# A change to a kernel

A Trainium2 kernel in raw Bass. Each change is traced through the code before it is run; then its result is given, and at the end why.

## The inputs

From the reference program:

~~~python
D_MODEL = 1024
BATCH = 1
SEQ = 512
DEPTH = 1
GRID_W = 64
PLE_DIM = 256
ATT_HEADS = 8
ATT_KV_HEADS = 2
HEAD_DIM = 128
Q_BLOCK = 128
ROPE_THETA = 10000.0
DN_HEADS = 8
DN_DK = 128
DN_DV = 128
CONV_K = 5
CHUNK = 64
EPS = 1e-6
ATT_W = ATT_HEADS * HEAD_DIM
KV_W = ATT_KV_HEADS * HEAD_DIM
DN_KW = DN_HEADS * DN_DK
DN_VW = DN_HEADS * DN_DV
IN_SIZES = (ATT_W, KV_W, KV_W, ATT_W,
            DN_KW, DN_KW, DN_VW, 2 * DN_HEADS, 2 * DN_HEADS, DN_VW,
            D_MODEL, D_MODEL)
IN_W = ATT_W + 2 * KV_W + ATT_W + 2 * DN_KW + DN_VW + 4 * DN_HEADS + DN_VW + 2 * D_MODEL
CTX_LEN = 256
GLA_HEADS = 4
GLA_DK = 64
GLA_DV = 128
GLA_WIDTH = GLA_HEADS * GLA_DV
GATE_RANK = 16
GATE_NORMALIZER = 16.0
POOL_WINDOWS = (2, 4, 8, 16)
POOL_GROUP = 128
POOL_WIDTH = POOL_GROUP * len(POOL_WINDOWS)
MIX_WIDTH = GLA_WIDTH + POOL_WIDTH
Q_COLS = GLA_HEADS * GLA_DK
K_COLS = GLA_HEADS * GLA_DK
V_COLS = GLA_WIDTH
G_COLS = GLA_WIDTH
A_COLS = 2 * GATE_RANK
OFF_K = Q_COLS
def setup_inputs(seed=0):
    out = dict(first_inputs(seed))
    for name, value in second_inputs(seed + 1).items():
        if name != "x":
            out[name + "_2"] = value
    return out
def setup_inputs(seed=0):
    import zlib
    import numpy as np
    out = dict(_drawn_inputs(seed))
    spreads = {}
    factors = {'q_norm': 7.639,
     'k_norm': 8.0,
     'ple_norm': 3.0,
     'norm1_g_2': 3.633,
     'b_decay_2': 3.991,
     'gla_norm_g_2': 23.201,
     'pool_scale_2': 15.747,
     'dn_norm': 5.037,
     'norm_post': 3.817,
     'norm2_g_2': 8.0}
    for name, (base, spread) in spreads.items():
        noise = np.random.default_rng([zlib.crc32(name.encode()), seed]).standard_normal(out[name].shape)
        drawn = base * np.exp(spread * noise) if base else spread * noise
        out[name] = __import__('jax').numpy.asarray(drawn.astype(out[name].dtype))
    for name, factor in factors.items():
        out[name] = (out[name] * factor).astype(out[name].dtype)
    return out
~~~

## The kernel

This version passes the check below. Parts that the changes do not touch are left out, as marked.

~~~python
import itertools
from contextlib import ExitStack
import numpy as np
import concourse.bass as bass
from concourse import mybir
F32 = mybir.dt.float32
U32 = mybir.dt.uint32
ALU = mybir.AluOpType
ACT = mybir.ActivationFunctionType
AXX = mybir.AxisListType.X
P = 128
SEQ, DM = 512, 1024
NT = SEQ // P
KC = DM // P
# ... lines 15 to 24 left out
H2, DK2, DV2 = 4, 64, 128
# ... lines 26 to 37 left out
WC = 256
CK = 64
NCK = SEQ // CK
C_ID, C_ONE, C_EPS = 0, 128, 256
C_SEL = C_EPS + 4
# ... lines 43 to 62 left out
    same = p // CH2 == f // CH2
# ... lines 64 to 176 left out
        self.i, self.per, self.at = None, {}, None
# ... lines 178 to 182 left out
    def did(self, ins, sem=None, also=()):
        sem = self.chain if sem is None else sem
        ins.then_inc(sem, 1)
        self.raised[sem] = self.raised.get(sem, 0) + 1
        self.eng.wait_ge(sem, self.value(self.raised, sem))
        for s in also:
            self.raise_(s)
# ... lines 190 to 196 left out
    def need(self, sem, n=1):
        self.followed[sem] = self.followed.get(sem, 0) + n
        self.eng.wait_ge(sem, self.value(self.followed, sem))
    def enter(self, i, raised, followed):
        self.i = i
        self.per = {}
# ... lines 203 to 208 left out
        self.at = (dict(self.raised), dict(self.followed))
    def done(self):
        self.i, self.per = None, {}
    def leave(self, turns):
        for table, before in ((self.raised, self.at[0]), (self.followed, self.at[1])):
# ... lines 214 to 217 left out
        self.i, self.per = None, {}
def build(nc, a, out, dumps):
    ctx = ExitStack()
    with ctx:
        def sb(name, *shape):
            return ctx.enter_context(nc.sbuf_tensor(name, [P, *shape], F32))
        def sem(name):
            return ctx.enter_context(nc.semaphore(name))
        const = sb("const", C_N)
        ident = const[:, C_ID:C_ID + P]
        ones = const[:, C_ONE:C_ONE + P]
        tri = [const[:, C_TA:C_TA + P], const[:, C_TB:C_TB + P]]
        same = const[:, C_SAME:C_SAME + P]
# ... lines 231 to 236 left out
        one = const[:, C_EPS + 2:C_EPS + 3]
        spare = const[:, C_EPS + 3:C_EPS + 4]
        fold = const[:, C_SEL:C_SEL + 32]
# ... lines 240 to 246 left out
        ss = small[:, 0:64]
# ... lines 248 to 263 left out
        top = [0]
        def at(off, *shape):
            n = int(np.prod(shape))
            assert off + n <= ARENA, (off, n)
            top[0] = off + n
            v = arena[:, off:off + n]
            if len(shape) == 1:
                return v
            names = "abcde"[:len(shape)]
            return v.rearrange(f"p ({' '.join(names)}) -> p {' '.join(names)}",
                               **{k: s for k, s in zip(names[1:], shape[1:])})
        K = 256
# ... lines 276 to 293 left out
        top[0] = B + 76 * K
# ... lines 295 to 325 left out
        top[0] = D + 16 * K
# ... lines 327 to 368 left out
        rowv = at(B + 80 * K, DM)
        rowv2 = at(top[0], DM)
        tmpB = at(top[0], 2, SEQ)
        junk = at(top[0], DM)
        xn = at(B + 16 * K, NT, DM)
# ... lines 374 to 376 left out
        g2T = at(B + 8 * K, H2, SEQ)
        catT = at(B + 16 * K, KC, SEQ)
# ... lines 379 to 385 left out
        la_at = top[0] = top[0] + DM
        la = at(top[0], NT + NTC, 512)
        G = top[0]
        pm = at(G, 2, NT, SEQ)
        pmT = at(top[0], 2, SEQ)
        top[0] = G + 2048
        kst_at = top[0]
        kst = at(top[0], NT + NTC, 512)
        sq4 = at(top[0], H2, SEQ)
        top[0] -= H2 * SEQ
# ... lines 396 to 403 left out
        scm01, scm23 = at(G, 4, SEQ), at(B + 66 * K, 4, SEQ)
        scm = [scm01[:, n] for n in range(4)] + [scm23[:, n] for n in range(4)]
# ... lines 406 to 410 left out
        zab = at(24 * K, 4, 512)
        rr = zab[:, 0]
        zabs = [zab[:, n] for n in range(4)] + [at(B + 16 * K, 2, 512)[:, n] for n in range(2)]
        x3 = x1
        x3n = at(B, NT, DM)
        h3T = h2T
        rowf = at(B + 16 * K, DM)
        rowg = at(B + 20 * K, DM)
        xg = at(B + 24 * K, 2, DM)
# ... lines 420 to 434 left out
        assert top[0] <= 24 * K
        lshift = at(ARENA - NG - NE, NG + NE)
        xe = at(24 * K, 2, KC, P)
        yb = at(0, 2, DM)
# ... lines 439 to 442 left out
        wout01 = at(top[0], 2, 2, DM)
# ... lines 444 to 446 left out
        ewt = at(top[0], NT, 2)
        slot_f = at(top[0], NT, 2)
        tmax = at(top[0], 16)
        turns_u = at(top[0], 2).bitcast(U32)
        index = at(top[0], ROUNDS * NP + 4).bitcast(U32)
        y_index = at(top[0], ROUNDS * NP).bitcast(U32)
# ... lines 453 to 459 stand in the diff
        win = [win01[:, 0], win01[:, 1], wslot01[:, :, :].rearrange("p a (c n) -> p (a c) n", n=2 * DE),
               at(Y, KC, 2 * DE), at(B, KC, 2 * DE), at(B + 32 * K, KC, 2 * DE)]
        top[0] = Y + KC * 2 * DE
        wout = [wout01[:, 0], wout01[:, 1], at(top[0], 2, DM), at(top[0], 2, DM)]
        assert top[0] <= after_ygat
        top[0] = after_ygat
# ... lines 466 to 468 left out
        wout += [at(top[0], 2, DM), at(16 * K, 2, DM)]
        dummy = const[:, 0:DM]
        wout_early = {(0, 0): gtrow[:, :], (0, 1): const[:, C_HEAD:C_HEAD + DM]}
# ... lines 472 to 484 left out
        def end_banks(t):
            return (psv, psv, pss, pss)[t][:, 2 * (t % 2):2 * (t % 2) + 2, :]
        def scratch(name, *shape):
            return nc.dram_tensor(name, list(shape), F32, kind="Internal").ap()
        xn_dram = scratch("xn_dram", SEQ + 1, DM)
        mix_dram = scratch("mix_dram", P * KC * SEQ)
        y_dram = scratch("y_dram", 2 * SEQ + 1, DM)
        x3_dram = scratch("x3_dram", SEQ, DM)
        gs_dram = scratch("gs_dram", 2, DM)
        psv = ctx.enter_context(nc.psum_tensor("psv", [P, 4, 512], F32))
        pss = ctx.enter_context(nc.psum_tensor("pss", [P, 4, 512], F32))
        names = """chain_v chain_s chain_p phase full_v free_v full_s free_s ld_const ld_vecs ld_rope
# ... lines 497 to 502 left out
            sprev_ready sc_ready o2_ready sq2_ready rt2_ready cat_ready x3_raw x3_ready h3_ready lg_ready
            lexp_ready ld_out half_win win_used wout_used ld_gs yb_ready hidT_ready sil_ready hid_ready out_ready picked_ready icol_ready rows_saved first_ready
# ... lines 505 to 531 left out
        slot_of, before, turn_of, last = [], [], [], {}
# ... lines 533 to 543 left out
        at_key = {key: n for n, (key, _, _, _) in enumerate(weights)}
        def slot_view(n):
            _, _, kc, m = weights[n]
# ... lines 547 to 555 left out
        assert FREED == 4 * HALF
# ... lines 557 to 580 left out
                steps.append(("ada_rows", i))
            if i in (5, 19):
                steps.append(("ada_turn", i))
        S_ATT = 2 + 1 + 8 + 4 + 8
        V_TURN = 9 + NT + 1 + 2
        score_job = {}
        for what, i in steps:
            if what == "scores":
                score_job[i] = S_ATT + len(score_job) + sum(w in ("head", "ada_rows", "ada_turn", "gate")
                                                            for w, _ in steps[:steps.index((what, i))])
        S_MOE = 2
        KK_AT = {8: (0, 1), 9: (2, 3)}
        V_CONV = V_TURN + NH * NT + 12
        V_ON = V_CONV + 24 + 3 + (NCK - 1) * 10 + 2
        SEVEN = [("qkv", 0), ("qkv", 2), ("qkv", 4),
                 ("ga", 0), ("ga", 2), ("bra", 0), ("bra", 2),
                 ("dz", 0), ("dz", 2), ("gd", 0), ("gd", 2), ("brd", 0), ("brd", 2),
                 ("wo", 0), ("wo", 2), ("pleg", 0), ("pleg", 2),
                 ("kv2", 0), ("vp2", 0), ("g2", 0), ("qp2", 0)]
        V_ATT = V_TURN + NH * NT
        SEVEN_JOB = [2, 5, 8, V_ATT, V_ATT + 3, V_ATT + 6, V_ATT + 9, V_ON, V_ON + 3, V_ON + 14, V_ON + 17, V_ON + 20, V_ON + 23,
# ... lines 602 to 628 left out
        def chunk(q, x):
            c = NCK - 1 - q if x else q
            return slice(c * CK, (c + 1) * CK)
        HX = [slice(0, CK), slice(CK, P)]
        def off_block(g, x):
            lower = x == g
            i, j = (32, 0) if lower else (0, 32)
            return slice(x * CK + i, x * CK + i + 32), slice(x * CK + j, x * CK + j + 32), j, i
# ... lines 637 to 642 left out
        def spread(v, n=P):
            return v.unsqueeze(2).broadcast_to([P, v.shape[1], n])
        def over(v, m):
            return v.unsqueeze(1).broadcast_to([P, m, v.shape[1]])
        def by4(v):
            return v.rearrange("p (h n) -> p h n", h=4)
        S_NORM = 219
# ... lines 650 to 657 left out
        def state_at(d, m2, n):
            if n < 4:
                return swork[:, n % 2, d, m2, :]
# ... lines 661 to 663 left out
            return sprev[:, d, m2, 2 * t + u, :]
        def scale_rows(eng, L, V, g):
            for x in range(2):
                o = inv_N[HX[x], g, :, :]
                b = inv_b[HX[x], g, :]
                rows_ = b.unsqueeze(2).broadcast_to([CK, 32, 32]) if x == g else b.unsqueeze(1).broadcast_to([CK, 32, 32])
# ... lines 670 to 674 left out
        def eliminate(L, V, g, j):
            m, w = 31 - j, j + 1
            t = inv_p[g][:, 0:m * w].rearrange("p (i c) -> p i c", c=w)
            L.did(V.tensor_tensor(t, inv_N[:, g, j + 1:32, j:j + 1].broadcast_to([P, m, w]),
# ... lines 679 to 689 left out
        def _(pe):
            L = Lane(pe, None)
            jobs = {"v": 0, "s": 0}
# ... lines 693 to 695 left out
            def bank(r):
                n = jobs[r]
                if n >= 4:
                    pe.wait_ge(s["free_" + r], n - 3)
                jobs[r] += 1
                return banks[r][:, n % 4, :]
# ... lines 702 to 780 left out
            def turn_chunks(v):
# ... lines 782 to 785 left out
                m.then_inc(s["full_s"], 1)
# ... lines 787 to 790 left out
            def ada_rows():
# ... lines 792 to 797 left out
                m.then_inc(s["full_s"], 1)
                used("s", ("ada", ada[0]), ("ada", ada[0] + 1))
                ada[0] += 2
            def ada_turn():
# ... lines 802 to 806 left out
                m.then_inc(s["full_s"], 1)
# ... lines 808 to 815 left out
            m.then_inc(s["full_s"], 1)
# ... lines 817 to 820 left out
            m.then_inc(s["full_s"], 1)
# ... lines 822 to 835 left out
            strips(bank("s"), w, hT, SEQ).then_inc(s["full_s"], 1)
# ... lines 837 to 866 left out
            for what, i in steps:
                h, t = divmod(i, NT)
                if what == "scores":
                    mm(bank("s"), qkT[:, h, t * P:(t + 1) * P], qkT[:, NH + h // (NH // NKV), :], start=True,
                       stop=True).then_inc(s["full_s"], 1)
# ... lines 872 to 878 left out
                elif what == "head":
                    L.need(s["pT_ready"], NT)
                    kv = 1280 + (i // (NH // NKV)) * HD
                    product(bank("s"), [(atok[:, k, kv:kv + HD], pT[:, i % 2, k, :]) for k in range(NT)])\
                        .then_inc(s["full_s"], 1)
# ... lines 884 to 909 left out
            def off_first(n):
# ... lines 911 to 914 left out
                for h in range(NH):
                    for x in range(2):
                        ib, jb, jc, _ = off_block(g, x)
                        m = mm(o[jb, h * 32:(h + 1) * 32], dC[ib, h, jc:jc + 32], TTb[ib, g, q * 8 + h, :], start=True,
                               stop=True)
                m.then_inc(s["full_s"], 1)
            def off_second(n):
# ... lines 922 to 924 left out
                for h in range(NH):
                    for x in range(2):
                        _, jb, _, _ = off_block(g, x)
                        m = mm(o[jb, h * 32:(h + 1) * 32], T32[jb, g, q * 8 + h, :], dZ[jb, h, :], start=True, stop=True)
                m.then_inc(s["full_s"], 1)
# ... lines 930 to 937 left out
            def new_values(n, hg):
# ... lines 939 to 948 left out
                m.then_inc(s["full_s"], 1)
# ... lines 950 to 968 left out
            for j in range(24 + 2):
# ... lines 970 to 988 left out
                if 0 <= i < 16:
# ... lines 990 to 994 left out
                    m.then_inc(s["full_s"], 1)
# ... lines 996 to 1002 left out
                if j in KK_AT:
                    pe.wait_ge(s["silu_ready"], NH)
                    for q in KK_AT[j]:
# ... lines 1006 to 1010 left out
                        m.then_inc(s["full_s"], 1)
# ... lines 1012 to 1112 left out
            for g in range(4 + 1):
# ... lines 1114 to 1119 left out
                if g >= 1:
                    L.need(s["mT_ready"])
                    o = bank("s")
                    mm(o, wpool[:, g - 1, :], pmT[:, (g - 1) % 2, :], start=True, stop=True)\
                        .then_inc(s["full_s"], 1)
# ... lines 1125 to 1127 left out
            for d in range(2):
                for m2 in range(2):
                    col = d * 256 + m2 * P
# ... lines 1131 to 1133 left out
                    m.then_inc(s["full_s"], 1)
# ... lines 1135 to 1137 left out
                    m.then_inc(s["full_s"], 1)
            for t in range(NT + NTC):
# ... lines 1140 to 1143 left out
                m.then_inc(s["full_s"], 1)
            def gate_row(c0):
                o = bank("s")
                for c in range(4):
                    m = mm(o[:, c * P:(c + 1) * P], mod[:, 16 + c0 + c, 0:1].broadcast_to([P, P]), ident,
                           start=True, stop=True)
                m.then_inc(s["full_s"], 1)
            L.need(s["kst_ready"], NT + NTC)
            L.need(s["k2_ready"])
            for n in range(12):
                if n in (3, 5):
                    gate_row(0 if n == 3 else 4)
                if n == 9:
                    pe.wait_ge(s["ld_wrt"], 32)
                    o = bank("s")
                    product(o[:, 0:NG + NE], [(mod[:, 24 + c, 0:1].broadcast_to([P, P]), wrt[:, c, :])
                                              for c in range(KC)]).then_inc(s["full_s"], 1)
                for d in range(2):
                    t, u = chunk_at(d, n)
                    o = bank("v")
                    tok = slice(u * CH2, (u + 1) * CH2)
                    for m2 in range(2):
                        for hh in range(2):
                            h = 2 * m2 + hh
                            m = mm(o[HX[hh], m2 * P:(m2 + 1) * P], kst[tok, t, d * 256 + h * 64:d * 256 + (h + 1) * 64],
                                   v2[tok, t, h * P:(h + 1) * P], start=True, stop=True)
                    m.then_inc(s["full_v"], 1)
                if n % 2 == 0 and n < 2 * H2:
                    m2, d = divmod(n // 2, 2)
# ... lines 1173 to 1175 left out
                    for t in range(NT):
                        tk = slice(t * P, (t + 1) * P)
                        m = [mm(o[hh][:, tk], kb[HX[hh], d, m2, tk], qb[HX[hh], d, m2, tk], start=True, stop=True)
# ... lines 1179 to 1181 left out
            L.need(s["sc_ready"], 2 * H2)
            L.need(s["sprev_ready"])
            for m2 in range(2):
                o = [bank("s"), bank("s")]
                for d in range(2):
                    for hh in range(2):
                        h = 2 * m2 + hh
                        for t in range(NT):
                            tk = slice(t * P, (t + 1) * P)
                            mm(o[hh][:, tk], v2[:, t, h * P:(h + 1) * P], scm[2 * h + d][:, tk],
                               start=(d == 0 and t == 0), stop=False, skip_group_check=True)
                    for c in range(8):
                        ck = slice(c * CH2, (c + 1) * CH2)
                        m = [mm(o[hh][:, ck], sprev[HX[hh], d, m2, c, :], qb[HX[hh], d, m2, ck], start=False,
                                stop=(d == 1 and c == 7), skip_group_check=True) for hh in range(2)]
                for hh in range(2):
                    m[hh].then_inc(s["full_s"], 1)
            products_by["attention", 0] = jobs["s"]
            wo2 = [slot(("wo2", 0)), slot(("wo2", 1))] + wo23
# ... lines 1201 to 1204 left out
                for c in range(KC):
                    if c == KC // 2:
                        L.need(s["half_ready"])
                    m = mm(o[:, 0:NG + NE], h3T[:, c, t * P:(t + 1) * P], wrt[:, c, :], start=(c == 0),
                           stop=(c == KC - 1))
                m.then_inc(s["full_v"], 1)
# ... lines 1211 to 1243 stand in the diff
                    used("v", ("wo2", 0), ("wo2", 1))
                turn_x3(t - 1)
                for b in range(2, 4):
                    token_tile("v", wo2[b], t, catT)
                if t == NT - 1:
                    leave_stage(6)
# ... lines 1250 to 1268 left out
            for c0 in (0, 4):
                o = bank("s")
                for c in range(4):
                    m = mm(o[:, c * P:(c + 1) * P], mod[:, 40 + c0 + c, 0:1].broadcast_to([P, P]), ident,
                           start=True, stop=True)
                m.then_inc(s["full_s"], 1)
# ... lines 1275 to 1282 left out
            m.then_inc(s["full_s"], 1)
            def turn_xg(o, k, h):
                for c in range(4):
                    m = tr(o[:, c * P:(c + 1) * P], xg[:, k, h * 4 + c::KC], ident)
                m.then_inc(s["full_v"], 1)
            def first_half(o, k, w, freed, second_half_ready, before):
# ... lines 1289 to 1298 left out
                m.then_inc(s["full_s"], 1)
            def turn_hid(o, k, before):
                for c in range(2):
                    m = tr(o[:, c * P:(c + 1) * P], hid[:, k, c::2], ident)
                    if before and c == 0:
                        m.then_inc(s[before], 1)
                m.then_inc(s["full_s"], 1)
            def second_half(banks_, k, n, before):
                for c0, o in zip((0, 512), banks_):
                    for c in range(2):
                        for x in range(2):
                            m = mm(o[x * CAP:(x + 1) * CAP, :], hidT[:, k, c, x * CAP:(x + 1) * CAP],
                                   wout_home(n, x, c)[:, c0:c0 + 512], start=(c == 0), stop=(c == 1))
                            if before and c0 == c == x == 0:
                                m.then_inc(s[before], 1)
                    m.then_inc(s["full_v"], 1)
            assert jobs["s"] % 4 == S_MOE, jobs["s"]
            v0, s0 = jobs["v"], jobs["s"]
            rounds = rounds_of(pe)
            with pe.Fori(0, rounds) as r:
# ... lines 1319 to 1324 left out
                def sbank():
                    n = s0 + round_s[0]
                    round_s[0] += 1
                    pe.wait_ge(s["free_s"], r * (2 * NP) + (n - 3))
                    return pss[:, n % 4, :]
                def turn_pair(n):
                    k = n % 2
                    pe.wait_ge(s[f"xg_k{k}"], r * (HALF * 16) + 16 * (n // 2 + 1))
                    for h in range(2):
                        turn_xg(vbank(), k, h)
                def first(n, before, between=lambda: None):
# ... lines 1336 to 1400 left out
        def _(sp):
            issued = [0]
            def load(dst, src, name):
                sp.dma_start(dst, src).then_inc(s[name], 16)
            def stream_to(key):
                while True:
                    n = issued[0]
                    k, src, _, _ = weights[n]
# ... lines 1409 to 1415 left out
            def load_win(n, x, part=0, parts=1):
                k = n % RING
                c = slice(part * KC // parts, (part + 1) * KC // parts)
                sp.dma_start(win[2 * k + x][:, c, :], win_src[n, x][:, c, :]).then_inc(s["ld_win", k], 16)
            def load_win_halves(n):
                k = n % RING
                for h, signal in ((0, s["half_win"]), (1, s["ld_win", k])):
                    c = slice(h * KC // 2, (h + 1) * KC // 2)
                    for x in range(2):
                        sp.dma_start(win[2 * k + x][:, c, :], win_src[n, x][:, c, :]).then_inc(signal, 16)
            def load_wout(n, x):
                k = n % RING
                sp.dma_start(wout[2 * k + x], wout_src[n, x]).then_inc(s["ld_wout", k], 16)
            def load_wout_early(x, c):
                sp.dma_start(wout_early[x, c], wout_src[RING, x][:, c, :]).then_inc(s["ld_pm", 0], 16)
            def save(t):
                sp.wait_ge(s["x3_ready"], t + 1)
                sp.dma_start(xn_dram[t * P:(t + 1) * P, :], x3n[:, t, :]).then_inc(s["ld_tile", t], 16)
                sp.dma_start(x3_dram[t * P:(t + 1) * P, :], x3[:, t, :]).then_inc(s["ld_tile", t], 16)
            def third_pair(t):
                sp.wait_ge(s["ld_tile", t], 48)
                sp.wait_ge(s["half_ready"], 2 * NT + NTC + t + 1)
                for x in range(2):
                    load_win(2, x, t, NT)
# ... lines 1440 to 1443 left out
            load(const[:, C_HEAD:], a["c_masks"][:, C_HEAD:], "ld_const")
            load(rope, a["c_rope"], "ld_rope")
            load(qkn[:, 0, :], a["q_norm"].partition_broadcast(P), "ld_rope")
            load(qkn[:, 1, :], a["k_norm"].partition_broadcast(P), "ld_rope")
            load(gpar[:, 0, :], a["a_log"].rearrange("a d h -> a (d h)").partition_broadcast(P), "ld_res")
            load(gpar[:, 1, :], a["dt_bias"].rearrange("a d h -> a (d h)").partition_broadcast(P), "ld_res")
            stream_to(("qkv", 3))
            sp.wait_ge(s["zeroed"], 2)
            load(y_dram[0:2 * SEQ, :].rearrange("(p r) (h n) -> p (r h) n", p=P, h=2),
                 arow.rearrange("p a n -> p (a n)").unsqueeze(1).broadcast_to([P, 16, 2 * WC]), "rows_saved")
# ... lines 1454 to 1456 left out
            for t in range(NTC):
                load(ctxt[:, t, :], a["ctx_2"][0, t * P:(t + 1) * P, :], "ld_ctx")
            load(mixT.rearrange("p c n -> p (c n)"), mix_dram.rearrange("(p n) -> p n", p=P), "mix_kept")
            load(rowv, a["norm_post"].partition_broadcast(P), "ld_res")
            load(rowv2, a["ple_norm"].partition_broadcast(P), "ld_res")
            stream_to(("gd", 3))
            load(pinT, a["p_t"], "ld_p")
            stream_to(("brd", 3))
            for t in range(NT):
                load(x1[:, t, :], a["x"][0, t * P:(t + 1) * P, :], "ld_res")
            load(wa2, a["w_a2"].rearrange("p (c n) -> p c n", n=32), "ld_p")
            stream_to(("vp2", 1))
            await_stage(sp, 4)
            load(bdec, a["b_decay_2"].rearrange("a d k -> a (d k)").partition_broadcast(P), "ld_small")
# ... lines 1471 to 1474 left out
            load(wpool, a["w_pool_2"][0].rearrange("g c d -> c g d"), "ld_small")
# ... lines 1476 to 1478 left out
            for q in range(4):
                for d in range(2):
                    load(wdec[32 * q + RANK * d:32 * q + RANK * (d + 1), d * 256:(d + 1) * 256],
# ... lines 1482 to 1486 left out
            stream_to(("wo2", 1))
            sp.wait_ge(s["ld_gs"], 32)
            load(gsp[:, :, :], gs_dram.rearrange("a (p c) -> p a c", p=P), "ld_gs")
            load(wrt[:, :, 0:4], a["w_router_group_2"][0].rearrange("(c p) n -> p c n", p=P), "ld_wrt")
            load(wrt[:, :, 4:36], a["w_router_expert_2"][0].rearrange("(c p) n -> p c n", p=P), "ld_wrt")
            sp.wait_ge(s["kst_ready"], NT + NTC)
            load(wo23[0], wo23_src[0], "ld_small")
            sp.wait_ge(s["sprev_ready"], 1)
            load(wo23[1], wo23_src[1], "ld_small")
            sp.wait_ge(s["full_s"], products_by["attention", 0])
# ... lines 1497 to 1502 stand in the diff
            r, many = products_by["block", len(weights) - 1]
# ... lines 1504 to 1519 stand in the diff
            for x, c in wout_early:
                load_wout_early(x, c)
            load(rowf, a["final_norm_g_2"].rearrange("(a n) -> a n", a=1).partition_broadcast(P), "ld_rowf")
            sp.wait_ge(s["lexp_ready"], 4)
            sp.wait_ge(s["turns_ready"], 2)
            load_wout(2, 1)
            rounds = rounds_of(sp)
            with sp.Fori(0, rounds) as r:
                def next_win(n):
                    for part in range(pieces[n]):
# ... lines 1530 to 1532 left out
                        else:
                            for x in range(2):
                                load_win(n, x, part, pieces[n])
                def next_wout(n, used):
                    sp.wait_ge(s["wout_used"], r * NP + used)
                    for x in range(2):
                        if n != RING or (x, 0) not in wout_early:
                            load_wout(n, x)
# ... lines 1541 to 1549 left out
                with sp.If(r + 1 < rounds):
                    for x, c in wout_early:
                        load_wout_early(x, c)
                    for k in range(RING):
                        used = max(n for n in range(NP) if n % RING == k) + 1
                        sp.wait_ge(s["win_used"], r * FREED + freed_by[used - 1])
                        for part in range(pieces[k]):
                            for x in range(2):
                                load_win(k, x, part, pieces[k])
# ... lines 1559 to 1562 left out
            def x3_again(t):
                sp.dma_start(x3[:, t, :], x3_dram[t * P:(t + 1) * P, :]).then_inc(s["ld_tile", t], 16)
# ... lines 1565 to 1568 left out
            for t in READ:
                if t in READ[2:]:
                    x3_again(t)
                for k in range(2):
                    sp.dma_start(ygat[:, k, t, :], y_dram[k * SEQ + t * P:k * SEQ + (t + 1) * P, :])\
                        .then_inc(s["ld_tile", t], 16)
            for n, t in enumerate(END):
                sp.wait_ge(s["out_ready"], n + 1)
                sp.dma_start(out[0, t * P:(t + 1) * P, :], x3[:, t, :]).then_inc(s["ld_out"], 16)
# ... lines 1578 to 1581 left out
        def _(act):
            L = Lane(act, s["chain_s"])
            seen = [0]
            A = nc.scalar.activation
            def full():
                L.need(s["full_s"])
                seen[0] += 1
                return pss[:, (seen[0] - 1) % 4, :]
            def evict(dst, n, sig, func=ACT.Copy, **kw):
# ... lines 1591 to 1594 left out
                L.did(A(dst, src, func, **kw), s[sig] if sig else None, [s["free_s"]])
# ... lines 1596 to 1599 left out
            def ada_rows():
                b = full()
                if not ada[0]:
                    act.wait_ge(s["rows_saved"], 16)
# ... lines 1604 to 1740 left out
            def off_first(n):
                g, _ = step_of(n)
                b = full()
                for x in range(2):
                    _, jb, _, _ = off_block(g, x)
                    L.did(A(dZ[jb, :, :], b[jb, 0:256].rearrange("p (h n) -> p h n", h=NH), ACT.Copy),
                          s["z_ready"] if x else None, [s["free_s"]] if x else [])
            def off_second(n):
                g, _ = step_of(n)
                act.wait_ge(s["tte_ready"], n + 1)
                b = full()
                for x in range(2):
                    _, jb, _, ic = off_block(g, x)
# ... lines 1754 to 1853 left out
            L.did(A(junk, mo[:, 0, :], ACT.Square, accum_out=ss[:, 0:1]), s["sums_ready"])
            root(ss[:, 0:NT])
            for t in range(NT):
                for c0 in (0, 512):
                    evict(et[:, t, c0:c0 + 512], 512, None)
            for t in range(NT):
                b = full()
                L.did(A(x1T[:, 4:8, t * P:(t + 1) * P], by4(b), ACT.Copy), None, [s["half_ready"], s["free_s"]])
# ... lines 1862 to 1872 left out
            def gated_squares(t):
                L.did(A(mo[:, t, :], et[:, t, :], ACT.Square, accum_out=ss[:, t:t + 1]), s["sums_ready"])
# ... lines 1875 to 1883 left out
            for t in range(NT):
                act.wait_ge(s["x1_ready"], NT + t + 1)
                L.did(A(sg[:, NT - 1, :], x1[:, t, :], ACT.Square, accum_out=ss[:, 32 + t:33 + t]))
                if t < 2:
                    context_value(t)
            L.did(A(ss[:, 32:32 + NT], ss[:, 32:32 + NT], ACT.Sqrt, bias=eps, scale=1.0 / DM), s["rs_out"])
# ... lines 1890 to 1895 left out
            corner_of(17, None, ACT.Copy, corner_c)
# ... lines 1897 to 1901 left out
            corner_of(18, None, ACT.Copy, corner_c)
# ... lines 1903 to 1908 left out
            corner_of(20, None, ACT.Copy, corner_c)
            for j in range(2):
                evict(q2T[:, j, :], SEQ, "k2_ready", ACT.Copy, scale=DK2 ** -0.5)
# ... lines 1912 to 1917 left out
            for g in range(4):
                b = full()
                L.did(A(catT[:, 4 + g, :], b, ACT.Copy, scale=cols[:, V_PS + g:V_PS + g + 1]), s["cat_ready"], [s["free_s"]])
            phase(5)
            for n in range(4):
                d, m2 = divmod(n, 2)
# ... lines 1924 to 1929 left out
                L.did(A(dec2[:, d, m2, 0:8], ends, ACT.Exp, scale=1.0 / GATE_NORM), s["bexp_ready"], [s["free_s"]])
                b = full()
                ends = b[:, 0:CTX].rearrange("p (c i) -> p c i", i=CH2)[:, :, CH2 - 1 if d == 0 else 0]
                L.did(A(dec2[:, d, m2, 8:12], ends, ACT.Exp, scale=1.0 / GATE_NORM), s["bexp_ready"], [s["free_s"]])
            for t in range(NT + NTC):
                evict(kst[:, t, :], 512, "kexp_ready", ACT.Exp, scale=1.0 / GATE_NORM)
            L.did(A(ss[:, 60:61], eps, ACT.Sqrt))
            for c0 in (0, 512):
# ... lines 1938 to 1947 stand in the diff
            act.sem_inc(s["phase"])
            for t in range(NT):
                if t:
                    turned(h3T, t - 1, gain[:, 16:24], None)
                if t == NT - 1:
                    turned(h3T, t, gain[:, 16:24], None)
                root(ss[:, t:t + 1])
            L.need(s["lg_ready"])
            L.did(A(lexp, lexp, ACT.Exp), s["lexp_ready"])
            for c0 in (0, 512):
                evict(rowg[:, c0:c0 + 512], 512, "lexp_ready")
            b = full()
            L.did(A(row_f[:, NP:], b[:, NP:ROUNDS * NP], ACT.Copy), s["lexp_ready"], [s["free_s"]])
            q0 = seen[0]
            def silu_of(k, job):
                L.need(s["full_s"])
                L.need(s["sil_used"])
                L.did(A(sil[:, k, :], pss[:, (q0 + job) % 4, 0:DE], ACT.Silu), None, [s["sil_ready"]])
            def hid_turned(k, job):
                L.need(s["full_s"])
                L.did(A(hidT[:, k, :, :], pss[:, (q0 + job) % 4, 0:2 * P].rearrange("p (c n) -> p c n", c=2),
                        ACT.Copy), None, [s["hidT_ready"], s["free_s"]])
            raised = {s["sil_ready"]: NP, s["hidT_ready"]: NP, s["free_s"]: NP, s["chain_s"]: 2 * NP, s["mask_kept"]: 1}
            followed = {s["full_s"]: 2 * NP, s["sil_used"]: NP, s["mask_turned"]: 1}
            rounds = rounds_of(act)
            with act.Fori(0, rounds) as r:
# ... lines 1974 to 1982 left out
                L.did(A(mask_t.rearrange("p t n -> p (t n)"), pss[:, q0 % 4, :], ACT.Copy), s["mask_kept"])
# ... lines 1984 to 1988 left out
            def root_of(n):
# ... lines 1990 to 1993 left out
                else:
                    act.wait_ge(s["x3_ready"], NT + n + 1 - sum(u in FOLDED for u in END[:n]))
                    x = x3[:, t, :]
                L.did(A(ygat[:, 0, t, :], x, ACT.Square, accum_out=ss[:, t:t + 1]), s["sq_ready"])
                L.did(A(ss[:, t:t + 1], ss[:, t:t + 1], ACT.Sqrt, bias=eps, scale=1.0 / DM), s["rs_out"])
            root_of(0)
            for t in FOLDED:
                act.wait_ge(s["ld_tile", t], 96)
                for k in range(2):
                    ins = A(ygat[:, k, t, :], ygat[:, k, t, :], ACT.Copy, scale=ewt[:, t, k:k + 1])
# ... lines 2004 to 2007 left out
        def _(pool):
# ... lines 2009 to 2019 left out
            def diagonal(n):
# ... lines 2021 to 2024 left out
                src = TT32[:, g, q * 8:(q + 1) * 8, :].unsqueeze(2).broadcast_to([P, NH, 2, 32])
                m = diag32.rearrange("p (a n) -> p a n", a=2).unsqueeze(1).broadcast_to([P, NH, 2, 32])
# ... lines 2027 to 2086 left out
            pool.wait_ge(s["full_s"], score_job[6 * NT - 1] + 1)
# ... lines 2088 to 2173 left out
            def gather(k, rows_):
                nc.gpsimd.indirect_dma_start(
                    xg[:, k, :], None, xn_dram, bass.IndirectOffsetOnAxis(rows_, 0),
                    bounds_check=SEQ, oob_is_err=False).then_inc(s[f"xg_k{k}"], 16)
# ... lines 2178 to 2190 left out
            pool.wait_ge(s["rows_saved"], 16 * 2)
# ... lines 2192 to 2230 left out
            for k in range(2):
                pool.wait_ge(s[f"xg_k{k}"], last * 16 + 32)
                pool.wait_ge(s[f"st_y{k}"], last * 16 + (32 - 16 * k))
        @block.vector
        def _(dve):
            L = Lane(dve, s["chain_v"])
            seen = [0]
            V = nc.vector
            def full():
                L.need(s["full_v"])
                seen[0] += 1
                return psv[:, (seen[0] - 1) % 4, :]
# ... lines 2243 to 2245 left out
            def squares(v, dst, j):
                L.did(V.tensor_tensor_reduce(j, v, v, 1.0, 0.0, ALU.mult, ALU.add, dst))
# ... lines 2248 to 2251 left out
            def mul(o, x, y, *sig):
                L.did(V.tensor_tensor(o, x, y, ALU.mult), *sig)
# ... lines 2254 to 2360 left out
            for i in range(NH * NT + 1):
                if i < NH * NT:
                    dve.wait_ge(s["full_s"], score_job[i] + 1)
# ... lines 2364 to 2681 left out
            for t in (0, 1):
                gated_embedding(t, 1)
                squares(et[:, t, :], ss[:, t:t + 1], junk)
# ... lines 2685 to 2687 left out
            L.did(V.reciprocal(ss[:, 32:32 + NT], ss[:, 32:32 + NT]))
# ... lines 2689 to 2700 left out
            for c0, n in ((0, SEQ), (SEQ, CTX)):
                b = full()
                L.did(V.tensor_copy(a2T[:, c0:c0 + n], b[:, 0:n]), s["a2_ready"], [s["free_v"]])
# ... lines 2704 to 2715 left out
            for g in range(4):
                b = full()
                if g >= 2:
                    dve.wait_ge(s["cat_ready"], g - 1)
# ... lines 2720 to 2726 left out
            for n in range(4):
                d, m2 = divmod(n, 2)
                L.need(s["bexp_ready"], 2)
                mul(qb[:, d, m2, :], q2T[:, m2, :], eb[:, n % 2, :])
                mul(kb[:, d, m2, :], k2T[:, m2, :], enb[:, n % 2, :], s["qb_ready"])
            for t in range(NT + NTC):
                L.need(s["kexp_ready"])
                kv = kst[:, t, :].rearrange("p (d n) -> p d n", d=2)
                mul(kv, kv, k2[:, t, :].unsqueeze(1).broadcast_to([P, 2, 256]), s["kst_ready"])
            L.did(V.memset(swork[:, 0, :, :, :], 0.0))
            for n in range(12):
                for d in range(2):
# ... lines 2739 to 2743 left out
                    ins = [V.scalar_tensor_tensor(state_at(d, m2, n + 1), state_at(d, m2, n), dec2[:, d, m2, c:c + 1],
                                                  b[:, m2 * P:(m2 + 1) * P], ALU.mult, ALU.add) for m2 in range(2)]
# ... lines 2746 to 2750 left out
                if n % 2 == 0 and n < 2 * H2:
                    m2, d = divmod(n // 2, 2)
                    for hh in range(2):
                        b = full()
                        mul(by4(scm[2 * (2 * m2 + hh) + d]), by4(b), over(blk[d], 4), s["sc_ready"], [s["free_v"]])
            L.raise_(s["sprev_ready"])
            for h in range(H2):
                L.need(s["rt2_ready"])
# ... lines 2759 to 2768 stand in the diff
                turned(h3T, t, gain[:, 16:24], None, "h3_ready")
            def logits(t):
                b = full()
# ... lines 2772 to 2778 stand in the diff
                    if t and b2 == 2:
                        turned_x3(t - 1)
                    cs = slice(b2 * WC, (b2 + 1) * WC)
                    b = full()
                    mul(tmp, b[:, 0:WC], gtrow[:, cs], s["free_v"])
                    add(x1[:, t, cs], x1[:, t, cs], tmp, s["x3_raw"] if b2 == 3 else None)
# ... lines 2785 to 2788 left out
                if t < NT - 1:
                    norm(t)
                    scale(x3n[:, t, :], x3[:, t, :], ss[:, t:t + 1], s["x3_ready"])
            turned_x3(NT - 1)
            norm(NT - 1)
            scale(x3n[:, NT - 1, :], x3[:, NT - 1, :], ss[:, NT - 1:NT], s["x3_ready"])
            iota = const[:, C_IOTA:C_IOTA + NE]
            rev = const[:, C_REV:C_REV + EPG]
            L.did(V.tensor_copy(ycol, spare.broadcast_to([P, 2])), s["index_ready"])
            scale(rthr, iota[:, 1:ROUNDS], float(CAP))
            logits(NT - 1)
            def along(v, m):
                return v.unsqueeze(2).broadcast_to([P, v.shape[1], m])
            def first_largest(hot, at_, v, most, tmp):
# ... lines 2803 to 2805 left out
                mul(tmp, tmp, over(rev[:, 0:n], NT))
                L.did(V.tensor_reduce(at_, tmp, AXX, ALU.max))
                L.did(V.tensor_tensor(hot, tmp, along(at_, n), ALU.is_ge))
            gmax, gat, e1, e2, at1, at2, den, _ = [rcol[:, k, :] for k in range(8)]
            ghot = rgrp[:, 1]
            first_largest(ghot, gat, lg[:, :, 0:NG], gmax, rgrp[:, 0])
            ghot_e = ghot.unsqueeze(3).broadcast_to([P, NT, NG, EPG])
            by_group = rexp.rearrange("p t (g e) -> p t g e", g=NG)
            mul(by_group, lg[:, :, 4:36].rearrange("p t (g e) -> p t g e", g=NG), ghot_e)
# ... lines 2815 to 2819 left out
            L.did(V.tensor_tensor(lexp[:, :, NG], e2, e1, ALU.subtract), s["lg_ready"])
            for k in range(2):
                o = pick[:, :, k, :].rearrange("p t (g e) -> p t g e", g=NG)
                mul(o, ghot_e, rhot[:, k].unsqueeze(2).broadcast_to([P, NT, NG, EPG]))
# ... lines 2824 to 2828 left out
            mul(rtok, pick, const[:, C_TOK:C_TOK + 2 * NT].rearrange("p (t k) -> p t k", k=2).unsqueeze(3)
                .broadcast_to([P, NT, 2, NE]))
# ... lines 2831 to 2834 left out
            L.did(V.reciprocal(ewt[:, :, 0], den))
            mul(ewt[:, :, 1], ewt[:, :, 0], e)
            b = full()
            place = b[:, 0:NT * NE].rearrange("p (t n) -> p t n", t=NT).unsqueeze(2).broadcast_to([P, NT, 2, NE])
            mul(rplace, pick, place)
# ... lines 2840 to 2849 left out
            first_round = slice(0, NP)
# ... lines 2851 to 2960 left out
~~~

## The check

Each version is built for the chip and then run in the instruction-level simulator with its race detector on. The run must end, and the outputs must be finite and agree with the reference within bounds. A version can fail by a data race, a semaphore race, a deadlock, NaN or inf, wrong values, a read of memory that it has not written, or a refusal by the build. The simulator fills memory that was never written with NaN and refuses most reads of bytes that still belong to an earlier tile.

## Change 1, to the kernel above

~~~diff
--- before.py
+++ after.py
@@ -453,7 +453,7 @@
         icol = at(top[0], 2).bitcast(U32)
         ycol = at(top[0], 2).bitcast(U32)
         zero = arow[:, 0, 0:P]
-        ygat = at(top[0], 2, NT, DM)
+        ygat = at(131 * K, 2, NT, DM)
         Y = top[0] - 2 * NT * DM
         after_ygat = top[0]
         tok_at = at(0, NT, 2, ROUNDS, NE)
@@ -1211,33 +1211,39 @@
             def turn_x3(t):
                 L.need(s["x3_raw"])
                 turn_features(x3[:, t, :])
+            first = [bank("v") for _ in range(4)]
+            def pooled_part(b):
+                for c in range(4, KC):
+                    mm(first[b][:, 0:WC], catT[:, c, 0:P], wo2[b][:, c, :], start=(c == 4), stop=False)
+            def spread_roots(t):
+                L.need(s["o2_ready"])
+                assert jobs["s"] == S_NORM + t, jobs["s"]
+                o = bank("s")
+                for h in range(H2):
+                    hq = slice(h * 32, (h + 1) * 32)
+                    m = mm(o[:, h * P:(h + 1) * P], fold[hq, 0:1].broadcast_to([32, P]), rr[hq, t * P:(t + 1) * P],
+                           start=True, stop=True)
+                m.then_inc(s["full_s"], 1)
+            L.need(s["cat_ready"], 4)
+            for b in range(2):
+                pooled_part(b)
             L.need(s["sq2_ready"], H2)
             o = bank("s")
             for h in range(H2):
                 m = mm(o[h * 32:(h + 1) * 32, :], ones[:, 0:32], sq4[:, h, :], start=True, stop=True)
             m.then_inc(s["full_s"], 1)
-            first = [bank("v") for _ in range(4)]
+            pooled_part(2)
+            spread_roots(0)
+            pooled_part(3)
+            L.need(s["cat_ready"])
             for b in range(4):
-                for c in range(4, KC):
-                    mm(first[b][:, 0:WC], catT[:, c, 0:P], wo2[b][:, c, :], start=(c == 4), stop=False)
-                if b == 1:
-                    L.need(s["o2_ready"])
-                    assert jobs["s"] == S_NORM, jobs["s"]
-                    for h in range(H2):
-                        hq = slice(h * 32, (h + 1) * 32)
-                        mm(bank("s"), fold[hq, 0:1].broadcast_to([32, P]), rr[hq, :], start=True, stop=True)\
-                            .then_inc(s["full_s"], 1)
-            L.need(s["cat_ready"], 4)
-            for c in range(2):
-                L.need(s["cat_ready"])
-                for b in range(4):
-                    mm(first[b][:, 0:WC], catT[:, c, 0:P], wo2[b][:, c, :], start=False, stop=False)
-            L.need(s["cat_ready"], 2)
-            for b in range(4):
-                for c in range(2, 4):
+                for c in range(4):
                     m = mm(first[b][:, 0:WC], catT[:, c, 0:P], wo2[b][:, c, :], start=False, stop=(c == 3))
                 m.then_inc(s["full_v"], 1)
+                if b < 3:
+                    spread_roots(b + 1)
             for t in range(1, NT):
+                L.need(s["cat_ready"])
                 for b in range(2):
                     token_tile("v", wo2[b], t, catT)
                 if t == NT - 1:
@@ -1497,6 +1503,9 @@
             for x in range(2):
                 load_win(0, x)
             load_wout(2, 0)
+            sp.wait_ge(s["full_s"], S_NORM)
+            for x in range(2):
+                load_wout(1, x)
             for t in range(NT - 1):
                 save(t)
                 third_pair(t)
@@ -1504,16 +1513,11 @@
             sp.wait_ge(s["full_" + r], many)
             load_win(1, 0)
             await_stage(sp, 6)
+            load_win(1, 1)
             for x in range(2):
                 load_wout(0, x)
+            load(xn_dram[SEQ:, :].rearrange("o (p n) -> (o p) n", p=KC), zero[0:KC, :], "rows_saved")
             save(NT - 1)
-            load(xn_dram[SEQ:, :].rearrange("o (p n) -> (o p) n", p=KC), zero[0:KC, :], "rows_saved")
-            load_win(1, 1)
-            for x in range(2):
-                load_wout(1, x)
-            sp.wait_ge(s["lg_ready"], 1)
-            for k in range(2):
-                sp.wait_ge(s[f"xg_k{k}"], 16)
             third_pair(NT - 1)
             for k in range(2):
                 sp.wait_ge(s[f"st_y{k}"], 16)
@@ -1938,10 +1942,12 @@
                 evict(gtrow[:, c0:c0 + 512], 512, None)
             evict(lshift, NG + NE, None)
             L.need(s["qb_ready"], 4)
-            for h in range(H2):
-                b = full()
-                L.did(A(sq4[:, h, :], b, ACT.Square), s["sq2_ready"])
-                L.did(A(catT[:, h, :], b, ACT.Copy), s["rt2_ready"], [s["free_s"]])
+            for m2 in range(2):
+                both = [(2 * m2 + n, full()) for n in range(2)]
+                for h, b in both:
+                    L.did(A(sq4[:, h, :], b, ACT.Square), s["sq2_ready"])
+                for h, b in both:
+                    L.did(A(catT[:, h, :], b, ACT.Copy), s["rt2_ready"], [s["free_s"]])
             evict(rr, SEQ, "rt2_ready", ACT.Sqrt, bias=eps, scale=1.0 / DV2)
             L.need(s["full_s"], H2)
             seen[0] += H2
@@ -2759,10 +2765,18 @@
                 o = catT[:, h, :]
                 L.did(V.scalar_tensor_tensor(o, o, cols[:, V_GLA:V_GLA + 1], g2T[:, h, :], ALU.mult, ALU.mult))
             L.need(s["rt2_ready"])
-            L.did(V.reciprocal(rr, rr), s["o2_ready"])
-            for h in range(H2):
-                dve.wait_ge(s["full_s"], S_NORM + H2)
-                mul(catT[:, h, :], catT[:, h, :], pss[:, (S_NORM + h) % 4, :], s["cat_ready"], [s["free_s"]])
+            def root_of_tile(t):
+                r = rr[:, t * P:(t + 1) * P]
+                L.did(V.reciprocal(r, r), s["o2_ready"])
+            def normed(t):
+                dve.wait_ge(s["full_s"], S_NORM + t + 1)
+                o = catT[:, 0:H2, t * P:(t + 1) * P]
+                mul(o, o, by4(pss[:, (S_NORM + t) % 4, :]), s["cat_ready"], [s["free_s"]])
+            root_of_tile(0)
+            for t in range(1, NT):
+                root_of_tile(t)
+                normed(t - 1)
+            normed(NT - 1)
             L.did(V.memset(zero, 0.0))
             tmp = scm01[:, 0, 0:WC]
             def turned_x3(t):
@@ -2772,7 +2786,7 @@
                 L.did(V.scalar_tensor_tensor(lg[:, t, :], b[:, 0:NG + NE], ss[:, t:t + 1], lshift, ALU.mult, ALU.add),
                       s["free_v"])
             def norm(t):
-                squares(x3[:, t, :], ss[:, t:t + 1], scm01[:, 2:4, :].rearrange("p a n -> p (a n)"))
+                squares(x3[:, t, :], ss[:, t:t + 1], zab[:, 2:4].rearrange("p a n -> p (a n)"))
                 inv_root(ss[:, t:t + 1], DM)
             for t in range(NT):
                 for b2 in range(4):
~~~

### Trace

1. Hunks in order.
- Layout: `ygat` moves from `top[0]` to `131 * K`; `Y`, `after_ygat`, `win[3]`, `wout[2]`, `wout[3]` follow.
- PE: `first` takes its four v banks earlier; pooled products are spread out; one sum goes to an s bank; four per-head spreads become `spread_roots(t)`, one s bank per token tile. Semaphores: `cat_ready`, `sq2_ready`, `o2_ready`, `full_s`, `full_v`.
- SP: `load_wout(1, x)` now follows `full_s >= S_NORM`; `load_win(1, 1)` and the `zero` store precede `save(NT - 1)`; waits on `lg_ready` and `xg_k{k}` are removed.
- ACT: two Squares, then two Copies, per `m2`.
- DVE: reciprocal and multiplication by tile of 128 tokens.
- DVE: the scratch of `norm` moves from `scm01[:, 2:4]` to `zab[:, 2:4]`.

2. Layout. K is 256 floats. `ygat` has 2·4·1024 = 8192 floats, which is 32 K, so it spans 131 K to 163 K. `Y` is 131 K and `after_ygat` 163 K. With DE = 256 (`hid` has two chunks of 128), `win[3]` covers 131 K to 147 K, `wout[2]` 147 K to 155 K and `wout[3]` 155 K to 163 K. `assert top[0] <= after_ygat` holds with equality. Whether `ycol` ends at or below 131 K depends on layout lines left out.

3. Does the ACT pairing block PE? The attention jobs are 214 to 217, since `spread_roots(0)` asserts `jobs["s"]` is 219 and the sum is 218. For `m2 = 0` PE raises both `full_s` after its loop, without needing a release between the two. ACT's two `full()` calls then pass. Jobs 216 and 217 need `free_s` 213 and 214, which do not involve 214 or 215. The order 0, 1, 2, 3 of the Copies agrees with DVE's one `rt2_ready` per head. No cycle.

4. Reuse of the s banks. Job 218 uses bank 2 and needs `free_s >= 215`, so job 214 is released. Jobs 219, 220, 221, 222 use banks 3, 0, 1, 2 and need 216, 217, 218, 219. The last value arrives with `evict(rr, ...)`, ACT's read of job 218. DVE cannot raise `free_s` earlier, because its first reciprocal follows `L.need(s["rt2_ready"])` after that eviction. So these counts cannot be met by the wrong increment.

5. Tile handshake. DVE runs root 0, root 1, normed 0, root 2, normed 1, root 3, normed 2, normed 3. PE's `spread_roots(0)` needs one `o2_ready`; it raises `full_s` to 220, which is `S_NORM + 0 + 1`. `normed(0)` reads bank 219 % 4 = 3 and brings `cat_ready` to 5. PE has taken 4 for the pools and now takes the fifth, finishes `first[0]`, and issues `spread_roots(1)` on bank 0. In the middle, `normed(1)` waits for 221. Last, `spread_roots(3)` gives 223 and `normed(3)` reads bank 2. PE's three needs in `for t in range(1, NT)` bring `cat_ready` to 8, which is 4 from ACT plus 4 from DVE. Four `o2_ready` increments meet four needs.

6. Data of that handshake. `o = catT[:, 0:H2, t * P:(t + 1) * P]` and `by4(pss[...])` are both [128, 4, 128], with head h in columns h·128. PE reads tile 0 of `catT` while DVE writes tile 1, which is disjoint. PE reads one slice of `rr` while DVE inverts another, also disjoint. One PSUM tensor input and an SBUF output are legal on VectorE. This closes.

7. The v banks. `first` needs all earlier v jobs released. PE passed `L.need(s["sprev_ready"])`, which DVE raises after its last `free_v` of the scan and scores. Each `first[b]` starts at c = 4 in its own bank and stops at c = 3, so no group clears another's bits. `L.need(s["cat_ready"], 4)` covers the pooled half. The load wait for `wo23` is not among the printed lines and is not decided here.

8. Inside `spread_roots`, what do four matmuls do to one bank? For t = 0, `o = bank("s")` is bank 3. Then:
- h = 0: operands `fold[0:32]` and `rr[0:32, 0:128]`, output `o[:, 0:128]`.
- h = 1: operands on partitions 32 to 63, output `o[:, 128:256]`.
- h = 2: partitions 64 to 95, output columns 256 to 383.
- h = 3: partitions 96 to 127, output columns 384 to 511.

Contraction is over 32 partitions, so each uses a different row tile. Each writes all 128 partitions of the same bank, hence the same four quadrants. Only the last carries `m.then_inc(s["full_s"], 1)`; nothing waits between them.

9. Does PE queue order close step 8? "TensorE: Matmul & The Clock Gate" says that matmuls on different row groups run concurrently, with starts about 4 ns apart, though they start and complete in order. "PSUM — Partial Sum Buffer" says different row tiles cannot access the same bank at once, and that two TensorE writes from different row tiles of one tiling mode into one bank × quadrant raise `PSUM_COLLISION` at four or more fp32 columns. Disjoint columns do not help. These writes are 128 columns wide, and program order does not separate them.

10. Was that hazard there before? The removed lines called `mm(bank("s"), fold[hq, ...], rr[hq, :], ...)`, a fresh bank for each h: four row tiles in four banks. Attention puts the `HX[hh]` row halves in `o[hh]`, two banks. `off_first` puts its two row tiles on different partition blocks `jb`. So the separation present in those places is lost in `spread_roots`, for every t from 0 to 3.

11. SP's early load. `full_s >= 219` means that the sum's read of `sq4` is complete. The scratch left `scm01[:, 2:4]` for 28 K to 32 K, while `tmp` stays at G. Whether G lies below 131 K is left out. DVE still uses `tmp` for tile 3 after PE's `leave_stage(6)`, and `load_win(1, 1)` no longer follows `x3_ready`. This stays open. The regions guarded by the removed `lg_ready` and `xg_k` waits are also among lines left out.

12. The moved `zero` store. DVE's `memset(zero)` completes before its first `x3_raw`; PE needs `x3_raw` in `turn_x3` before `leave_stage(6)`; SP awaits stage 6. The source is ready. `rows_saved` still totals 32. This closes.

13. Weighing. The counts, shapes and pairings hold. The fault shown by printed lines is the shared bank in `spread_roots`, first met at t = 0 on every schedule: four row tiles write one bank and the same quadrants with no wait. The possible overlap of `load_win(1, 1)` with `tmp` comes later and is unproved. The forecast is a PSUM bank conflict; the main uncertainty is whether the check treats two writes of one engine as such.

Verdict before the run: it fails with a data race (chance of passing: 42 in 100).

### Result

The version failed with a data race.

~~~text
PsumBankConflict: PSUM bank conflict (core 0): PE WRITE(pss) and the earlier PE WRITE(pss) both use PSUM bank 7, partitions 0-31, and nothing orders them: the earlier instruction is PE instruction #3748 and engine PE is only synchronized with PE instructions through #3743. PSUM collision: two Tensor Engine matmuls from different row tiles (stationary operands at SBUF partitions 0 and 32, tiling mode 32x128) write the same PSUM bank quadrant (partitions 0-127 and 0-127) without ordering. The PE array runs different row tiles of one tiling mode concurrently; on trn2 this is NRT error 1004 (PSUM_COLLISION) at 4 or more fp32 columns per matmul and silently wrong sums at 1-2 columns.
Prior Instruction I-4875 :  PE Matmult wait:S[free_s]>=216 out=[dt.float32@pss_set+1536:[[2048, 128], [1, 128]]] in=[dt.float32@arena_set+6144:[[44100, 32], [1, 128]], dt.float32@const_set+260:[[1592, 32], [0, 128]]] start_tensor_calc=True stop_tensor_calc=True tile_size=(32, 128) tile_position=(0, 0) 
Current Instruction I-4876 :  PE Matmult out=[dt.float32@pss_set+1664:[[2048, 128], [1, 128]]] in=[dt.float32@arena_set+1417344:[[44100, 32], [1, 128]], dt.float32@const_set+51204:[[1592, 32], [0, 128]]] start_tensor_calc=True stop_tensor_calc=True tile_size=(32, 128) tile_position=(32, 0) 
~~~

## Trying a fix

Steps 8 to 10 found this fault. Bank 7 is `pss` bank 3, job 219: the h = 0 and h = 1 matmuls of `spread_roots(0)`, writing at +1536 and +1664 from row tiles at partitions 0 and 32. A repair must keep the one bank per token tile but use one row tile; `ident` columns do so.

~~~diff
--- before.py
+++ after.py
@@ -1221,7 +1221,6 @@
                 o = bank("s")
                 for h in range(H2):
-                    hq = slice(h * 32, (h + 1) * 32)
-                    m = mm(o[:, h * P:(h + 1) * P], fold[hq, 0:1].broadcast_to([32, P]), rr[hq, t * P:(t + 1) * P],
-                           start=True, stop=True)
+                    m = mm(o[:, h * P:(h + 1) * P], ident[:, h * 32:h * 32 + 1].broadcast_to([P, P]),
+                           rr[:, t * P:(t + 1) * P], start=True, stop=True)
                 m.then_inc(s["full_s"], 1)
             L.need(s["cat_ready"], 4)
~~~

Column 32h of `ident` picks row 32h of `rr`, so each product contracts over all 128 partitions and no row tiles remain. The sum fills all four 32-row blocks, so unselected rows add finite values times zero. Job and semaphore counts stay as traced. The remaining risk is a second fault in the moved layout or the earlier `load_win(1, 1)`, whose distance from `tmp` rests on left-out lines; the move of `norm`'s scratch suggests that this was provided for. Chance of passing: 85 in 100.

The patched version passed the check.

The run confirms that `ident` columns cure the fault: one full-height tile serves all four products, and values agree. Nothing of the change is given up and no order is added. It is not the only repair, as the word "must" before the patch suggests: a bank for each head, or a completion wait between the four matmuls, would also keep the row tiles apart, but would give up the one bank per tile or add order. The forecast's word on the distance of `tmp` was a guess at left-out lines; the pass shows no fault there. The order of the `free_s` raises, in step 4, could still be made firm. The patched version was not run on a chip.

## Why change 1 failed

"PSUM — Partial Sum Buffer" gives the rule: different row tiles of one tiling mode may not write one bank quadrant unordered, even at disjoint columns. In-order PE issue does not help, since different row tiles run concurrently in the array. Before the change each head had its own `bank("s")`.

A run on a chip would likely fail: the page measured error 1004 for this pattern from four fp32 columns per matmul up. This kernel on a chip is not run.

The trace in hindsight. The forecast of failure was right, and steps 8 to 10 decided it; the result settles the doubt left in step 13.

Step 4 is false where it says "DVE cannot raise `free_s` earlier". `did` attaches `rt2_ready` to the instruction and raises `free_s` only afterwards, so DVE may pass `rt2_ready` and add its own `free_s` at `normed(0)` first. Job 222's wait for 219 can then be met without ACT's raise. The data stay safe, because `rt2_ready` already marks the end of ACT's read of job 218.

The patched version keeps this order and passed, so the check reported no race there; `dve.wait_ge(s["free_s"], S_NORM)` before `normed(0)` would make the count firm. Steps 2, 7 and 11 rested partly on left-out lines.

To carry over. When matmuls from several row tiles of one tiling mode are packed into one PSUM bank, check that they do not write the same quadrant with no wait or explicit drain between them, whatever the columns. When a handshake changes, check which raise comes after the one the other engine waits on.
